# A change to a kernel

A Trainium2 kernel in raw Bass. Each change is traced through the code before it is run; then its result is given, and at the end why.

## The inputs

From the reference program:

~~~python
D_MODEL = 1024
BATCH = 1
SEQ = 512
DEPTH = 1
CHUNK = 64
N_META = 16
EPS = 1e-6
POOL_GROUPS = 4
POOL_WINDOWS = (2, 4, 8, 16)
POOL_WIDTH = D_MODEL // 4
POOL_GDIM = POOL_WIDTH // POOL_GROUPS
CONV_WIDTH = D_MODEL // 4
CONV_KSIZE = 31
FOX_HEADS = 8
FOX_HEAD_DIM = 64
FOX_WIDTH = FOX_HEADS * FOX_HEAD_DIM
Q_BLOCK = 128
N_BRANCH = 3
IN_SPLITS = (POOL_WIDTH, CONV_WIDTH, CONV_WIDTH, FOX_WIDTH, FOX_WIDTH, FOX_WIDTH, FOX_HEADS, N_BRANCH * D_MODEL)
N_IN = sum(IN_SPLITS)
N_GROUPS = 4
EXPERTS_PER_GROUP = 4
N_EXPERTS = N_GROUPS * EXPERTS_PER_GROUP
TOP_K = 2
EXPERT_HIDDEN = D_MODEL // 4
DEPTH_2 = 2
HEAD_DIM = 64
N_HEADS = D_MODEL // HEAD_DIM
A_KV_HEADS = 4
CMP_BLOCK = 32
CMP_STRIDE = 16
CMP_HIDDEN = 256
SEL_BLOCK = 64
N_SELECT = 16
WINDOW_A = 512
QUERY_BLOCK = 128
B_KV_HEADS = 2
WINDOW_B = 128
N_A_LAYERS = max(1, DEPTH_2 // 2)
D_FF = 2816
CONV_WIDTH_2 = 3
ROPE_THETA = 10000.0
NEG = -1e30
FORCE = 1e6
A_IN_COLS = sum(A_SPLIT)
def setup_inputs(seed=0):
    out = dict(first_inputs(seed))
    for name, value in second_inputs(seed + 1).items():
        if name != "x":
            out[name + "_2"] = value
    return out
def setup_inputs(seed=0):
    import zlib
    import numpy as np
    out = dict(_drawn_inputs(seed))
    spreads = {}
    factors = {'pool_b': 4.098,
     'conv_b': 4.715,
     'conv_ln_g': 3.561,
     'conv_ln_b': 4.772,
     'router_g_b': 3.297,
     'router_e_b': 8.0,
     'norm_attn_2': 7.506,
     'norm_ffn_2': 2.764,
     'kv_norm_2': 8.0,
     'b_sinks_2': 20.997,
     'ffn_conv_b_2': 2.81,
     'final_norm_2': 8.075}
    for name, (base, spread) in spreads.items():
        noise = np.random.default_rng([zlib.crc32(name.encode()), seed]).standard_normal(out[name].shape)
        drawn = base * np.exp(spread * noise) if base else spread * noise
        out[name] = jnp.asarray(drawn.astype(out[name].dtype))
    for name, factor in factors.items():
        out[name] = (out[name] * factor).astype(out[name].dtype)
    return out
~~~

## The kernel

This version passes the check below. Parts that the changes do not touch are left out, as marked.

~~~python
from contextlib import ExitStack
import numpy as np
import concourse.bass as bass
from concourse import mybir
F32 = mybir.dt.float32
F32R = mybir.dt.float32r
ALU = mybir.AluOpType
ACT = mybir.ActivationFunctionType
AX = mybir.AxisListType.X
P = 128
D = 1024
C = D // P
SEQ, META = 512, 16
T1, T2 = SEQ + META, SEQ
HALF = T1 // 2
QT = SEQ // P
HD = 64
EPS = 1e-6
NEG = -1e30
KC = 8
UNIT = KC * P
POOL_W, CONV_W, FOX_H, KS = 256, 256, 8, 31
FOX_W = FOX_H * HD
N_GRP, PER_GRP = 4, 4
N_EXP, EXP_HID = 16, 256
NH, A_G, B_G = 16, 4, 2
CMP_B, CMP_S, CMP_HID = 32, 16, 256
NC = SEQ // CMP_S - CMP_B // CMP_S + 1
WIN_B = 128
DFF = 2816
# ... lines 31 to 36 stand in the diff
         ("ffn0_in", 2 * FC), ("ffn0_out", 24),
         ("q3", 8), ("k3", 1), ("v3", 1), ("wo3", 8), ("ffn1_in", 2 * FC), ("ffn1_out", 24)]
U = {}
N_UNITS = 0
for _name, _count in PARTS:
    U[_name] = N_UNITS
    N_UNITS += _count
SLOTS = 4
AHEAD = 3
PICKS = 2
PAIRED = PICKS * SEQ
TILES = PAIRED // P
# ... lines 49 to 77 left out
R = {}
N_RES = 0
for _name, _count in STAGES:
    R[_name] = N_RES
    N_RES += _count
PAIRS = 4
STAGED = [("ot1", 4), ("merge", 48), ("wo1", 8), ("cmp", 2), ("rope2", 24), ("wo2", 8), ("ffn0_in", 2 * FC),
          ("ffn0_out", 8), ("q3", 16), ("k3", 2), ("wo3", 8), ("ffn1_in", 2 * FC), ("ffn1_out", 8)]
E0 = {}
N_EV = 0
for _name, _count in STAGED:
    E0[_name] = N_EV
    N_EV += _count
EV_SLOTS = 4
# ... lines 92 to 94 left out
ITEMS = {"fox": FOX_ITEMS, "nsa0": NSA_ITEMS, "nsa1": NSA_ITEMS, "swa": SWA_ITEMS}
CHUNKS = {"fox": 4, "nsa0": 4, "nsa1": 4, "swa": 8}
# ... lines 97 to 100 left out
MASKS = {"fox": 1, "nsa0": 1, "nsa1": 1, "swa": 1}
A0, Q0, O0, M0 = {}, {}, {}, {}
W0 = {"nsa0": 0, "nsa1": 4 * len(NSA_ITEMS), "swa": 8 * len(NSA_ITEMS)}
_a = _q = _o = _m = 0
for _name, _items in ITEMS.items():
    A0[_name], Q0[_name], O0[_name], M0[_name] = _a, _q, _o, _m
    _n = len(_items) * CHUNKS[_name]
    _a, _q, _m = _a + _n, _q + CHUNKS[_name], _m + _n * MASKS[_name]
# ... lines 109 to 115 stand in the diff
for _name, _count in ALONE:
    L0[_name] = N_ALONE
    N_ALONE += _count
X0 = {"n1": 0, "n2": C, "na0": 2 * C, "nf0": 3 * C, "na1": 4 * C, "kv": 5 * C, "nf_1": 6 * C}
HID0 = {"pool": 0, "conv": 2, "merge": 4, "ffn0": 12, "ffn1": 12 + FC}
SQ0 = {"n1": 0, "ln": C, "n2": C + 2, "nf1": 2 * C + 2, "nf0": 3 * C + 2, "na1": 4 * C + 2, "nf_1": 5 * C + 2, "nfin": 6 * C + 2}
SUMS = {"n1": 2, "ln": 2, "n2": 2, "nf1": 2, "nf0": 2, "na1": 2, "nf_1": 2, "nfin": 2}
S0 = {_name: sum(list(SUMS.values())[:_i]) for _i, _name in enumerate(SUMS)}
ADD0 = {_name: _i * (C - 2) for _i, _name in enumerate(("n1", "n2", "nf0", "na1", "nf_1", "nfin"))}
def split_before(m):
    if m < M_HID:
        return m
    step, u = divmod(m + 2, 6)
    return M_SPLIT * step - 1 + u - (u > M_HID) if m < M_UNITS - M_OUT else M_SPLIT * CELLS - 1 + (m == M_UNITS - 1) * 0
def split_unit(m):
    return m < M_UNITS and (m < M_HID or (m + 2) % 6 != M_HID if m < M_UNITS - M_OUT else m == M_UNITS - 1)
def hidden_done(c):
    return M_HID if c == 0 else 6 * c + 2
def output_done(c):
    return M_UNITS if c == CELLS - 1 else 6 * c + 10
def hidden_result(c):
    return R["cells"] + (2 * c - 1 if c else 0)
def output_result(c):
    return R["cells"] + (2 * c + 2 if c < CELLS - 1 else 2 * CELLS - 1)
ROPE0 = {"rope2": 1, "q3": 13, "k3": 21}
DONE0 = {"fg": 0, "ln": 1, "router": 3, "nf1": 4, "ffn0": 6, "ffn1": 6 + FC}
def build(nc, stream, experts, x_in, vecs_in, consts_in, invcnt_in, iota_in, out):
    with ExitStack() as ctx:
# ... lines 144 to 153 left out
        raw = sb("raw", [P, SLOTS, UNIT])
# ... lines 155 to 161 left out
        EV = sb("staged", [P, EV_SLOTS, 2 + T1])
# ... lines 163 to 182 left out
        def over(name, shape, dt=F32, at=None):
            size = 4
            for s in shape[1:]:
                size *= s
            start = cursor[0] if at is None else at
            if at is None:
                cursor[0] += -(-size // 32) * 32
            assert start + size <= end_bytes, (name, start + size, end_bytes)
            return nc.alloc_sbuf_tensor_at(name, shape, dt, offset=arena_at + start)
# ... lines 192 to 235 left out
        MARK = brief("marks", [P, QT, N_EXP])
        SOFAR = brief("marks_before", [P, QT + 1, N_EXP])
# ... lines 238 to 249 left out
        q2_at = cursor[0]
        Q2 = over("q2", [P, 8, SEQ])
        ks_at = cursor[0]
        KSEL = over("k_sel", [P, 2, SEQ])
        KWIN = over("k_win", [P, 2, SEQ])
        VSEL = over("v_sel", [P, QT, 2 * P])
        VWIN = over("v_win", [P, QT, 2 * P])
        KCMP = over("k_cmp", [P, 2, 32])
        VCMP = over("v_cmp", [P, A_G, HD])
        HIDC = over("cmp_hidden", [P, 2, A_G * NC])
        EO = over("kv_even_odd", [P, 4, 2, SEQ // 2])
# ... lines 261 to 269 stand in the diff
        V3 = over("v3", [P, QT, P])
        IDR = over("ident_r", [P, P], F32R)
        BANDR = over("band_r", [P, 2 * P], F32R)
        COSR = over("cos_over_root", [P, SEQ])
        SINR = over("sin_over_root", [P, SEQ])
        VFM = over("v_feature_major", [P, SEQ])
        PS = ctx.enter_context(nc.psum_tensor("psum", [P, 8, 512], F32))
        raw_loaded = [sem(f"raw_loaded{s}") for s in range(SLOTS)]
# ... lines 278 to 285 left out
        hi_split = sem("hi_split")
        split_ready = sem("split_ready")
        unit_used = sem("unit_used")
        lin_done = sem("lin_done")
        lin_free = sem("lin_free")
        ev_used = sem("ev_used")
# ... lines 292 to 306 left out
        dve_ready = sem("dve_ready")
# ... lines 308 to 344 left out
        def const(name, width=None, rows=P, start=0):
            a = C0[name] + start
            return consts[0:rows, a:a + (width if width else dict(CONSTS)[name])]
        def vec(name, i=0):
            return vecs[:, V0[name] + i:V0[name] + i + 1]
        ident = const("ident")
# ... lines 351 to 353 left out
        def pair(r):
            return PS[:, 2 * (r % PAIRS):2 * (r % PAIRS) + 2, :]
        def halves(ap):
            return ap.rearrange("p (a n) -> p a n", a=2)
        def staged(e, width, shift=2):
            return EV[:, e % EV_SLOTS, shift:shift + width]
# ... lines 360 to 374 left out
        def number(kind, i, n, per=1, count=A0):
# ... lines 376 to 386 left out
        def keys_of(kind, i, n):
# ... lines 388 to 390 left out
            if kind == "swa":
                first = max(t - 1, 0)
                return K3[:, first * P:(t + 1) * P], P * (t + 1 - first)
            gp, b = int(kind[3]), ITEMS[kind][n][2]
# ... lines 395 to 397 left out
        def key_tiles(kind, n):
# ... lines 399 to 401 left out
            if kind == "swa":
                first = max(t - 1, 0)
# ... lines 404 to 431 left out
        def out_place(kind, i, n):
            half, t = ITEMS[kind][n][0:2]
            first = 4 * int(kind[3]) if kind != "swa" else 0
# ... lines 435 to 450 left out
        def _(sp):
# ... lines 452 to 459 left out
            first = U["kc"] // SLOTS
            with sp.Fori(1, first) as i:
                for s in range(SLOTS):
                    sp.wait_ge(unit_used, i * SLOTS + (s + 1 - SLOTS))
                    sp.dma_start(raw[:, s, :], stream[i * SLOTS + s, :, :]).then_inc(raw_loaded[s], 16)
            for m in range(M_HID):
                sp.wait_ge(unit_used, U["kc"] + m + 1 - SLOTS)
                sp.dma_start(moe_slot("raw", m), experts[m, :, :]).then_inc(m_loaded[m], 16)
            sp.wait_ge(walk_ready, 1)
            sp.wait_ge(lin_done, L0["xt"] + 2 * QT)
# ... lines 470 to 478 left out
            for m in range(M_UNITS - M_OUT, M_UNITS):
                sp.wait_ge(m_used, m + 1 - M_SLOTS)
                sp.dma_start(moe_slot("raw", m % M_SLOTS), experts[6 * N_EXP + m - M_UNITS, :, :]).then_inc(m_loaded[m % M_SLOTS], 16)
            for s in range(SLOTS):
                sp.wait_ge(m_used, (M_UNITS - 1 - s) // M_SLOTS * M_SLOTS + s + 1)
                sp.dma_start(raw[:, s, :], stream[first * SLOTS + s, :, :]).then_inc(raw_loaded[s], 16)
            with sp.Fori(first + 1, N_UNITS // SLOTS) as i:
                for s in range(SLOTS):
                    sp.wait_ge(unit_used, i * SLOTS + (s + 1 - SLOTS))
                    sp.dma_start(raw[:, s, :], stream[i * SLOTS + s, :, :]).then_inc(raw_loaded[s], 16)
            for n in range(N_UNITS // SLOTS * SLOTS, N_UNITS):
                sp.wait_ge(unit_used, n + 1 - SLOTS)
                sp.dma_start(raw[:, n % SLOTS, :], stream[n, :, :]).then_inc(raw_loaded[n % SLOTS], 16)
# ... lines 492 to 496 left out
        def _(pool):
# ... lines 498 to 504 left out
            pool.wait_ge(lin_done, L0["gath"] + C)
            for k in range(TILES):
                pool.memset(Y[:, k, :], 0.0).then_inc(y_zeroed, 1)
            pool.wait_ge(lin_done, L0["scat"] + C)
            pool.memset(EV[:, :, 0:2], 0.0).then_inc(pads_zeroed, 1)
        @block.tensor
        def _(pe):
            def take_pair(r):
                if not isinstance(r, int) or r >= PAIRS:
                    pe.wait_ge(lin_free, r - (PAIRS - 1))
            def three(outs_, slot, k, moving, start, stop):
                for p, (wt, part) in enumerate(((w_hi, 0), (w_hi, 1), (w_lo, 0))):
                    for o, m in zip(outs_, moving):
                        last = pe.matmul(o, wt[:, slot, k * P:(k + 1) * P], m[part], start=start and p == 0, stop=stop and p == 2,
                                         skip_group_check=True)
                return last
            def moving_of(hi, lo, t):
                if t == T1:
                    return [(hi[:, 0:HALF], lo[:, 0:HALF]), (hi[:, HALF:T1], lo[:, HALF:T1])]
                return [(hi, lo)]
            def out_of(rslot, t):
                return [PS[:, 2 * rslot, 0:HALF], PS[:, 2 * rslot + 1, 0:HALF]] if t == T1 else [PS[:, 2 * rslot, :]]
            def unit(n, slot, r, rslot, t, src, ready=None, chunks=range(KC), first=True, last=True, ends=True):
                pe.wait_ge(split_ready, n + 1)
                if first:
                    take_pair(r)
                chunks = list(chunks)
                for j, k in enumerate(chunks):
                    if ready is not None:
                        pe.wait_ge(ready[0], ready[1] + (j + 1) * (ready[2] if len(ready) > 2 else 1))
                    hi, lo = src(j)
                    mm = three(out_of(rslot, t), slot, k, moving_of(hi, lo, t), first and j == 0, last and j == len(chunks) - 1)
                mm.then_inc(unit_used if ends else lin_done, 1)
            def two_units(n, r, t, src, ready):
                pe.wait_ge(split_ready, n + 2)
                take_pair(r)
                take_pair(r + 1)
                for k in range(KC):
                    pe.wait_ge(ready[0], ready[1] + k + 1)
                    hi, lo = src(k)
                    for u in range(2):
                        mm = three(out_of((r + u) % PAIRS, t), (n + u) % SLOTS, k, moving_of(hi, lo, t), k == 0, k == KC - 1)
                        if k == KC - 1:
                            mm.then_inc(unit_used, 1)
            def x_of(t):
                return lambda k: (XH[:, k, T1 - t:T1], XL[:, k, T1 - t:T1])
            def turn(r, source, t):
# ... lines 552 to 555 left out
                mm.then_inc(lin_done, 1)
            def token_units(n0, r0, count, t, src, spare0, scaled0=None):
                for x, (c, turned_) in enumerate(turning_order(count)):
                    r = r0 + x
                    if turned_:
                        if scaled0 is None:
                            pe.wait_ge(lin_free, r0 + turning_order(count).index((c, False)) + 1)
# ... lines 563 to 577 left out
            def rotate(e, r, width=T2):
                take_pair(r)
                pe.matmul(pair(r)[:, 0, 0:width], const("rot"), staged(e, width), start=True, stop=True).then_inc(lin_done, 1)
            def rope_chunks(n0, r0, e0, count, src, ready=None, summed=None):
                for c in range(count + 1):
# ... lines 583 to 590 left out
                    if c:
                        before = 2 * (c - 1) - (1 if c > 1 else 0)
                        pe.wait_ge(lin_free, r0 + before + 1)
                        rotate(e0 + before, r0 + 2 * c if c < count else r0 + 2 * count - 1)
            def attention(kind, results):
                body, depth, lag = len(ITEMS[kind]), DEPTH[kind], LAG[kind]
                nsa, fox = kind in ("nsa0", "nsa1"), kind == "fox"
                def step(i, n):
                    if exists(kind, i, n):
# ... lines 600 to 608 left out
                        if kind == "swa":
                            pe.matmul(scores(kind, n)[:, 0:keys], IDR[:, :], BANDR[:, 2 * P - keys:], start=True, stop=False,
                                      skip_group_check=True)
                        for c in range(0, keys, 512):
                            w = min(512, keys - c)
                            mm = pe.matmul(scores(kind, n)[:, c:c + w], q, k[:, c:c + w], start=kind != "swa", stop=kind != "fox",
                                           skip_group_check=kind in ("fox", "swa"))
# ... lines 616 to 635 left out
                    if exists(kind, i, n - lag - 1) and not (meta and exists(kind, i, n - lag)):
# ... lines 637 to 639 left out
                        if nsa and m % 3 == 0 and exists(kind, i, n - lag - 1 - 6):
                            pe.wait_ge(o_ready, at(i, body // 3, O0[kind] + (n - lag - 1) // 3 - 1))
                        if not nsa and exists(kind, i, n - lag - 3):
                            pe.wait_ge(o_ready, number(kind, i, n - lag - 2, 1, O0))
                        def output(c, m, j, first, last):
                            _, width, src, tile = key_tiles(kind, m)[j]
# ... lines 646 to 664 left out
            def turn_outputs(r0, count, ot, t):
                for c in range(count):
# ... lines 667 to 671 left out
                    mm.then_inc(lin_done, 1)
            def residual(name, t, src, ready):
                n0, r0 = U[name], R[name]
# ... lines 675 to 688 left out
            def hidden_of(part):
                return lambda k: (HIDH[:, (part * KC + k) * SEQ:(part * KC + k + 1) * SEQ],
                                  HIDL[:, (part * KC + k) * SEQ:(part * KC + k + 1) * SEQ])
            def ffn(layer, norm):
                n0, r0 = U[f"ffn{layer}_in"], R[f"ffn{layer}_in"]
                unit(n0, n0 % SLOTS, r0, r0 % PAIRS, T2, x_of(T2), (x_ready, X0[norm]))
                gathered_sum(norm, T2)
                for j in range(1, 4):
                    unit(n0 + j, (n0 + j) % SLOTS, r0 + j, (r0 + j) % PAIRS, T2, x_of(T2))
                with pe.Fori(1, FC // 2) as i:
                    for j in range(4):
                        unit(n0 + i * 4 + j, (n0 + j) % SLOTS, r0 + i * 4 + j, (r0 + j) % PAIRS, T2, x_of(T2))
                n0, r0 = U[f"ffn{layer}_out"], R[f"ffn{layer}_out"]
                with pe.Fori(0, 2) as i:
                    for j in range(4):
                        for part in range(3):
                            m = 3 * j + part
                            pe.wait_ge(hid_ready, HID0[f"ffn{layer}"] + min(FC, (part + 1) * KC))
                            unit(n0 + i * 12 + m, (n0 + m) % SLOTS, r0 + i * 4 + j, (r0 + j) % PAIRS, T2, hidden_of(part),
                                 chunks=range(min(KC, FC - part * KC)), first=part == 0, last=part == 2)
            pe.wait_ge(ones_loaded, 16)
            gathered_sum("n1", T1)
            r = R["in1"]
            two_units(U["pool"], r, T1, x_of(T1), (x_ready, X0["n1"]))
            for n in range(U["bv"], U["v1"]):
                unit(n, n % SLOTS, r + n - U["pool"], (r + n - U["pool"]) % PAIRS, T1, x_of(T1))
            for c in range(2):
                r = R["pool"] + c
                take_pair(r)
                pe.wait_ge(consts_loaded, 16)
                pe.wait_ge(dve_ready, c + 1)
# ... lines 720 to 722 left out
                mm.then_inc(lin_done, 1)
            token_units(U["v1"], R["v1"], 4, T1, x_of(T1), 4)
            take_pair(R["ln"])
            for c in range(2):
                pe.wait_ge(dve_ready, 3 + c)
# ... lines 728 to 730 left out
            mm.then_inc(lin_done, 1)
# ... lines 732 to 737 left out
            pe.wait_ge(dve_ready, 6)
            attention("fox", R["ot1"])
            turn_outputs(R["ot1"], 4, OT1[:, 1:QT + 1, :], T2)
            with pe.Fori(0, 4) as i:
                for m in range(2):
# ... lines 743 to 745 left out
                    pe.wait_ge(hid_ready, HID0["merge"])
                    pe.wait_ge(ev_used, E0["merge"])
# ... lines 748 to 757 left out
            for i in range(QT):
                for part, x in enumerate((XH, XL)):
# ... lines 760 to 764 left out
                    mm.then_inc(lin_done, 1)
            pe.wait_ge(dve_ready, 7)
            r = R["rank"]
            take_pair(r)
            pe.matmul(pair(r)[:, 0, 0:QT * N_EXP], const("before"), MARK[:, :, :].rearrange("p t e -> p (t e)"), start=True, stop=False,
                      skip_group_check=True)
            sofar = SOFAR[:, :, :].rearrange("p t e -> p (t e)")
            pe.matmul(pair(r)[:, 0, 0:QT * N_EXP], const("ones"), sofar[:, 0:QT * N_EXP], start=False, stop=True, skip_group_check=True)
            pe.matmul(pair(r)[:, 1, 0:N_EXP], const("ones"), sofar[:, QT * N_EXP:], start=True, stop=True).then_inc(lin_done, 1)
            pe.wait_ge(gat_ready, QT)
            pe.wait_ge(lin_free, R["rank"])
# ... lines 776 to 797 left out
            def cell_outputs(c):
# ... lines 799 to 804 left out
                for half in range(2):
                    mm = pe.matmul(pair(r)[:, half, :], HT[:, b, :], moe_slot("raw", s)[:, half * 512:(half + 1) * 512], start=True, stop=False,
                                   skip_group_check=True)
# ... lines 808 to 848 left out
            for c in range(2):
                spread(c, [TILES - 1]).then_inc(lin_done, 1)
            for c in range(2, C):
                take_pair(R["scat"] + c)
                spread(c, range(TILES)).then_inc(lin_done, 1)
            for c in range(2):
                n, r = U["kc"] + c, R["kc"] + c
                unit(n, n % SLOTS, r, r % PAIRS, T2, x_of(T2), None if c else (x_ready, X0["na0"]))
            take_pair(R["nf1"])
            pe.wait_ge(two_added, 2 * C - 1)
            for o, sums in enumerate((SQ[:, 0, 0:T2], TS[:, 2, 0:T2])):
                pe.matmul(pair(R["nf1"])[:, o, 0:T2], const("ones"), sums, start=True, stop=True).then_inc(sq_used, 1)
            for c in range(2):
# ... lines 862 to 896 stand in the diff
            attention("nsa1", R["wo2"])
            residual("wo2", T2, lambda k: (o_hi(k, T2), o_lo(k, T2)), (o_ready, O0["nsa0"], 2 * QT))
            ffn(0, "nf0")
            rope_chunks(U["q3"], R["q3"], E0["q3"], 8, x_of(T2), (x_ready, X0["na1"]), "na1")
            r = R["kv3"]
            pe.wait_ge(x_ready, X0["kv"] + C)
            for x, n in enumerate((U["k3"], U["v3"])):
                unit(n, n % SLOTS, r + x, (r + x) % PAIRS, T2, lambda k: (o_hi(k, T2), o_lo(k, T2)))
# ... lines 905 to 915 left out
        def _(act):
            moe_ahead = [True]
            def moe_high(m):
                if split_unit(m):
                    s = m % M_SLOTS
                    act.wait_ge(m_loaded[s], 16 * (m // M_SLOTS + 1))
                    act.activation(moe_slot("hi", s), moe_slot("raw", s), ACT.Copy).then_inc(mw_hi, 1)
            def high_weights(n, i=None, per=0):
                if i is None and n >= N_UNITS:
# ... lines 925 to 930 stand in the diff
                act.activation(w_hi[:, slot, :], raw[:, slot, :], ACT.Copy).then_inc(hi_split, 1)
            def by_unit(n):
                act.wait_ge(unit_used, n + 1)
            def alone(l):
                act.wait_ge(lin_done, l + 1)
            def result(rslot, t):
                return PS[:, 2 * rslot:2 * rslot + 2, 0:HALF] if t == T1 else PS[:, 2 * rslot, :]
            def shaped(ap, t):
                return halves(ap) if t == T1 else ap
            def evacuate(rslot, dst, t, func=ACT.Copy, **more):
                act.activation(shaped(dst, t), result(rslot, t), func, **more).then_inc(lin_free, 1)
            def stage(rslot, e, eslot, t, func=ACT.Copy, back=EV_SLOTS - 1, **more):
                if not isinstance(e, int) or e - back > 0:
                    act.wait_ge(ev_used, e - back)
                evacuate(rslot, EV[:, eslot, 2:2 + t], t, func, **more)
            def squares(stage_, src, ready, count=C):
                for c in range(count):
                    s = SQ0[stage_] + c
                    if ready is not None:
                        act.wait_ge(ready[0], ready[1] + c + 1)
# ... lines 951 to 962 left out
            def high_parts(count0, t, hi):
                for c in range(C):
                    act.wait_ge(y_ready, count0 + c + 1)
                    act.activation(hi(c), TS[:, c % 2, 0:t], ACT.Copy).then_inc(hi_ready, 1)
# ... lines 967 to 979 left out
            def stage_queries(kind, i, half):
# ... lines 981 to 985 left out
                act.activation(QSTAGE[rows, half, 0:q.shape[-1]], q[rows, :], ACT.Copy).then_inc(q_staged, 1)
            def attention(kind, following=None):
                body, depth, lag = len(ITEMS[kind]), DEPTH[kind], LAG[kind]
                extra = 1 if kind == "swa" else 0
                last = CHUNKS[kind] - 1
# ... lines 991 to 1043 left out
            def residual(name, t, norm, units=1, scaled=False):
                root_table()
                for c in range(C):
                    last = U[name] + units * c + units - 1
# ... lines 1048 to 1068 left out
            def rope_results(name, n0, count, scale_from, between=None):
                r0, e0 = R[name], E0[name]
# ... lines 1071 to 1212 left out
            def hidden_hi(c):
# ... lines 1214 to 1217 left out
                act.activation(HT[:, c % 2, :], tiles[:, 0:P], ACT.Copy).then_inc(ht_copied, 1)
                act.activation(HTH[:, c % 2, :], tiles[:, P:2 * P], ACT.Copy).then_inc(ht_hi, 1)
            def output_hi(k):
                act.wait_ge(y_added, k + N_EXP)
                act.activation(YH[:, k, :], Y[:, k, :], ACT.Copy).then_inc(y_hi, 1)
            cell_input(0)
            for c in range(CELLS):
# ... lines 1225 to 1234 left out
                if c == 0:
                    act.wait_ge(lin_free, R["slots"] + 1)
# ... lines 1237 to 1254 left out
            for c in range(C):
                act.wait_ge(lin_free, R["scat"] + c + 1)
# ... lines 1257 to 1260 left out
                act.activation(XH[:, c, META:T1], TS[:, c % 2, 0:T2], ACT.Copy).then_inc(hi_ready, 1)
            for c in range(4):
# ... lines 1263 to 1269 left out
                act.activation(EO[:, c, :, :], pair(r)[:, 0, :].rearrange("p (n a) -> p a n", a=2), ACT.Copy).then_inc(lin_free, 1)
                high_weights(U["kc"] + c + AHEAD)
            act.wait_ge(scaled, 6)
            for par in range(2):
                for g2 in range(2):
                    act.dma_start(PAIR[par * HD:(par + 1) * HD, :, g2, :], EO[g2 * HD:(g2 + 1) * HD, :, par, :])\
                       .then_inc(pairs_moved, 16)
            def keep_tok2(c, ps):
                tiles = ps[:, 0, :].rearrange("p (i n) -> p i n", i=QT)
                if c == 0:
                    act.activation(gate48[:, :, :], tiles[:, :, 0:3 * NH], ACT.Sigmoid).then_inc(lin_free, 1)
                else:
# ... lines 1282 to 1304 stand in the diff
            act.wait_ge(rope_ready, ROPE0["rope2"] + 4 + CHUNKS["nsa0"] + 1)
            stage_queries("nsa0", 0, 0)
            attention("nsa0", "nsa1")
            act.wait_ge(rope_ready, ROPE0["q3"])
            attention("nsa1")
            residual("wo2", T2, "nf0", scaled=True)
# ... lines 1311 to 1313 left out
            def kv_high(c):
                for x in kv_chunks(c):
                    act.wait_ge(y_ready, X0["kv"] + x + 1)
                    act.activation(o_hi(x, T2), TS[:, x % 2, 0:T2], ACT.Copy).then_inc(hi_ready, 1)
# ... lines 1318 to 1330 left out
            act.activation(V3[:, :, :], pair(r + 3)[:, 0, :].rearrange("p (i n) -> p i n", i=QT), ACT.Copy).then_inc(lin_free, 2)
# ... lines 1332 to 1337 left out
        def _(dve):
            steps = [0]
            moe_ahead = [True]
            def moe_low(m):
                if split_unit(m):
                    s = m % M_SLOTS
                    dve.wait_ge(mw_hi, split_before(m) + 1)
                    dve.tensor_tensor(moe_slot("lo", s), moe_slot("raw", s), moe_slot("hi", s).bitcast(F32), ALU.subtract).then_inc(m_ready, 1)
            def low_weights(n, i=None, per=0):
                if i is None and n >= N_UNITS:
# ... lines 1348 to 1353 stand in the diff
                dve.tensor_tensor(w_lo[:, slot, :], raw[:, slot, :], w_hi[:, slot, :].bitcast(F32), ALU.subtract)\
                   .then_inc(split_ready, 1)
            def then(ins):
                steps[0] = steps[0] + 1
                ins.then_inc(dve_step, 1)
                dve.wait_ge(dve_step, steps[0])
            def parts(src, hi, lo):
                then(dve.tensor_copy(hi, src))
                return dve.tensor_tensor(lo, src, hi.bitcast(F32), ALU.subtract)
# ... lines 1363 to 1365 left out
            def normed(gain, count0, t, hi, lo, used):
                if used:
                    dve.wait_ge(unit_used, used)
# ... lines 1369 to 1385 left out
            def residual(name, t, norm, gain=None, units=1):
                if gain:
                    dve.wait_ge(unit_used, U[name])
# ... lines 1389 to 1393 left out
                for c in range(C):
                    last = U[name] + units * c + units - 1
# ... lines 1396 to 1399 left out
                    dve.tensor_tensor(h, h, staged(E0[name] + c, t), ALU.add).then_inc(ev_used, 1)
                    if c >= 2:
                        add_squares(c - 1)
                    if gain:
                        x = X0[norm] + c
                        dve.wait_ge(ev_used, E0[name] + c + 1)
# ... lines 1406 to 1411 left out
            def attention(kind):
                body, lag = len(ITEMS[kind]), LAG[kind]
                nsa = kind in ("nsa0", "nsa1")
                late = lag + (2 if kind == "fox" else 3)
                def step(i, n):
                    if exists(kind, i, n - late):
# ... lines 1418 to 1426 left out
                        elif kind == "swa" or m % 3 == 2:
                            rows, col = out_place(kind, c, m)
                            per = len(ITEMS[kind]) if kind == "swa" else len(ITEMS[kind]) // 3
# ... lines 1430 to 1454 left out
                    if exists(kind, i, n):
                        per = MASKS[kind]
# ... lines 1457 to 1485 left out
            def rotated(stage_, n0, count, dest, cos, sin, between=None):
                r0, e0 = R[stage_], E0[stage_]
                for c in range(count):
                    low_weights(n0 + c + AHEAD)
                    at = 2 * c - (1 if c else 0)
# ... lines 1491 to 1501 left out
            def ffn(layer):
                n0, r0, e0 = U[f"ffn{layer}_in"], R[f"ffn{layer}_in"], E0[f"ffn{layer}_in"]
                w0 = V0[f"fw{layer}"]
                before, per = steps[0], 2 * 6
                dve.wait_ge(pads_zeroed, 8)
                with dve.Fori(0, FC // 2) as i:
                    steps[0] = i * per + before
                    for j in range(2):
                        for m in (2 * j, 2 * j + 1):
                            slot = (e0 + m) % EV_SLOTS
# ... lines 1512 to 1567 left out
            for c in range(2):
                y = sig[:, c, :]
                then(dve.tensor_scalar(y, glu[:, c, 0:T1], vec("conv_w", c * KS), vec("conv_b", c), ALU.mult, ALU.add))
                for k in range(1, KS):
                    ins = dve.scalar_tensor_tensor(out=y, in0=glu[:, c, k:k + T1], scalar=vec("conv_w", c * KS + k), in1=y,
# ... lines 1573 to 1690 left out
            for i in range(QT):
                ins = dve.tensor_tensor(SOFAR[:, i + 1, :], SOFAR[:, i, :], MARK[:, i, :], ALU.add)
# ... lines 1693 to 1738 left out
            slot = row("slot", TILES).unsqueeze(2).to_broadcast([P, TILES, N_EXP])
# ... lines 1740 to 1825 left out
            def next_input(c):
                if c:
                    add_both(c - 1)
                dve.wait_ge(lin_free, R["scat"] + c + 1)
# ... lines 1830 to 1845 left out
            for c in range(C):
                dve.wait_ge(lin_done, L0["scat"] + c + 1)
                dve.tensor_tensor(H[:, c, META:T1], H[:, c, META:T1], pair(R["scat"] + c)[:, 0, :], ALU.add).then_inc(lin_free, 1)
# ... lines 1849 to 1864 left out
            for c in range(4):
# ... lines 1866 to 1868 left out
                if c:
                    low_weights(U["kc"] + c + AHEAD)
            def over_roots(c):
                dve.wait_ge(lin_free, R["tok2"] + turning_order(5).index((c, False)) + 1)
                dve.tensor_tensor(spare(c, T2), spare(c, T2), both, ALU.mult).then_inc(scaled, 1)
# ... lines 1874 to 1884 stand in the diff
            normed_in_place("final1", root1, range(C // 2, C))
            then(dve.tensor_tensor(COSR2[:, :], const("cosq"), both, ALU.mult))
            then(dve.tensor_tensor(SINR2[:, :], const("sinq"), both, ALU.mult))
            over_roots(2)
            dve.wait_ge(lin_free, R["tok2"] + 3)
            for t in range(QT):
                g = gate48[:, t, 0:3 * NH:3]
                ins = dve.tensor_scalar(g, g, vec("cvalid", t), None, ALU.mult)
                then(ins)
# ... lines 1894 to 1915 stand in the diff
            dve.tensor_tensor(ta, k_, cosc, ALU.mult).then_inc(ev_used, 1)
            dve.tensor_tensor(tb, kr, sinc, ALU.mult).then_inc(ev_used, 1)
            dve.wait_ge(ev_used, E0["cmp"] + 2)
            dve.tensor_tensor(KCMP[:, :, 0:NC], ta, tb, ALU.add).then_inc(rope_ready, 1)
            rotated("rope2", U["ks"], 12, lambda c: KSEL[:, c, :] if c < 2 else KWIN[:, c - 2, :] if c < 4 else Q2[:, c - 4, :],
# ... lines 1921 to 1927 left out
            dve.tensor_tensor(COSR[:, :], const("cosq"), TS[:, 2, 0:T2], ALU.mult).then_inc(mask_ready, 1)
            dve.tensor_tensor(SINR[:, :], const("sinq"), TS[:, 2, 0:T2], ALU.mult).then_inc(mask_ready, 1)
            zero_other_heads()
            dve.tensor_copy(IDR[:, :], ident).then_inc(mask_ready, 1)
            dve.tensor_copy(BANDR[:, :], const("band")).then_inc(mask_ready, 1)
            dve.wait_ge(mask_ready, 2)
            dve.wait_ge(unit_used, U["q3"])
            def kv_input(c):
                for x in kv_chunks(c):
                    dve.wait_ge(rope_ready, ROPE0["q3"] + c + 1)
                    dve.wait_ge(x_ready, X0["kv"] + x)
                    dve.tensor_scalar(TS[:, x % 2, 0:T2], H[:, x, META:T1], vec("kv", x), None, ALU.mult).then_inc(y_ready, 1)
                    dve.wait_ge(hi_ready, X0["kv"] + x + 1)
# ... lines 1941 to 1943 left out
            dve.wait_ge(unit_used, U["v3"] + 1)
# ... lines 1945 to 1949 left out
            dve.tensor_tensor(TS[:, 0, 0:T2], staged(e, T2), COSR[:, :], ALU.mult).then_inc(ev_used, 1)
            dve.tensor_tensor(TS[:, 1, 0:T2], staged(e + 1, T2), SINR[:, :], ALU.mult).then_inc(ev_used, 1)
            dve.wait_ge(ev_used, e + 2)
# ... lines 1953 to 1959 left out
def units_of(w):
    rows, cols = w.shape
    w = w.reshape(rows // UNIT, KC, P, cols // P, P).transpose(3, 0, 2, 1, 4)
    return w.reshape(-1, P, UNIT)
# ... lines 1964 to 1967 left out
def lay_stream(a):
# ... lines 1969 to 1971 left out
    seq = [units_of(x) for x in (pool, bv, bg, padded(fg, P), q, v, k)]
    branch = units_of(np.concatenate([np.asarray(a[n])[0] for n in ("w_out_a", "w_out_b", "w_out_c")], axis=0))
    gate = units_of(gates).reshape(3, C, P, UNIT)
    seq.append(np.concatenate([gate, branch[None]], axis=0).transpose(1, 0, 2, 3).reshape(-1, P, UNIT))
    seq.append(units_of(np.asarray(a["w_o"])[0]))
    seq.append(units_of(padded(np.concatenate([np.asarray(a["router_g"])[0], np.asarray(a["router_e"])[0]], axis=1), P)))
    w = np.asarray(a["a_w_in_2"])[0]
    q, kc, vc, ks, vs, kw, vw, gl = np.split(w, np.cumsum([NH * HD] + [A_G * HD] * 6), axis=1)
# ... lines 1980 to 1986 stand in the diff
        w = units_of(np.asarray(a["ffn_w_in_2"])[layer]).reshape(2, FC, P, UNIT).transpose(1, 0, 2, 3).reshape(-1, P, UNIT)
        o = np.zeros((3 * UNIT, D), np.float32)
        o[:DFF] = np.asarray(a["ffn_w_out_2"])[layer]
        return [w, units_of(o)]
    seq += ffn(0)
    k, v = np.split(np.asarray(a["b_w_kv_2"]), 2, axis=1)
    q = np.asarray(a["b_w_q_2"])[0].reshape(D, B_G, 8, HD).transpose(0, 2, 1, 3).reshape(D, D)
    wo = np.asarray(a["b_w_out_2"])[0].reshape(B_G, 8, HD, D).transpose(1, 0, 2, 3).reshape(D, D)
# ... lines 1995 to 2027 left out
def lay_consts(a):
# ... lines 2029 to 2038 left out
    ends = np.arange(NC) * CMP_S + CMP_B - 1
# ... lines 2040 to 2050 left out
    w2k = np.zeros((P, 2, 2, P), f)
# ... lines 2052 to 2079 left out
~~~

## The check

Each version is built for the chip and then run in the instruction-level simulator with its race detector on. The run must end, and the outputs must be finite and agree with the reference within bounds. A version can fail by a data race, a semaphore race, a deadlock, NaN or inf, wrong values, a read of memory that it has not written, or a refusal by the build. The simulator fills memory that was never written with NaN and refuses most reads of bytes that still belong to an earlier tile.

## Change 1, to the kernel above

~~~diff
--- before.py
+++ after.py
@@ -31,6 +31,7 @@
 FC = DFF // P
 SCALE = HD ** -0.5
 CMP_UNITS = 8
+CMP_ROWS = A_G * NC
 PARTS = [("pool", 2), ("bv", 2), ("bg", 2), ("fg", 1), ("q1", 4), ("v1", 4), ("k1", 4),
          ("merge", 32), ("wo1", 8), ("router", 1),
          ("kc", 2), ("vc", 2), ("gl", 1), ("vs", 2), ("vw", 2), ("cmp", CMP_UNITS), ("ks", 2), ("kw", 2), ("q2", 8), ("wo2", 8),
@@ -109,7 +110,7 @@
     _o += _n // 3 if _items is NSA_ITEMS else _n
 def at(i, stride, base=0):
     return i * stride + base
-ALONE = [("pool", 2), ("v1", 4), ("ln", 1), ("ot1", 4), ("merge", 16), ("routerT", 1), ("xt", 2 * QT), ("rank", 1), ("gath", C), ("slots", 1), ("scat", C), ("tok2", 5), ("cmp", 3),
+ALONE = [("pool", 2), ("v1", 4), ("ln", 1), ("ot1", 4), ("merge", 16), ("routerT", 1), ("xt", 2 * QT), ("rank", 1), ("gath", C), ("slots", 1), ("scat", C), ("tok2", 5), ("cmp", 5),
          ("rope2", 12), ("q3", 8), ("k3", 1), ("v3", 1)]
 L0 = {}
 N_ALONE = 0
@@ -261,9 +262,9 @@
         PAIR = over("kv_pairs", [P, 4, 2, SEQ // 2])
         COSR2 = over("cos_over_roots", [P, SEQ])
         SINR2 = over("sin_over_roots", [P, SEQ])
-        BLK = over("cmp_blocks", [P, CMP_B // 2, A_G * NC], at=ks_at)
-        BLKH = over("cmp_blocks_hi", [P, CMP_B // 2, A_G * NC], F32R, at=q2_at)
-        BLKL = over("cmp_blocks_lo", [P, CMP_B // 2, A_G * NC], F32R, at=q2_at + CMP_B // 2 * A_G * NC * 4)
+        blk_bytes = CMP_B // 2 * CMP_ROWS * 4
+        BLK = [over("cmp_blocks_k", [P, CMP_B // 2, CMP_ROWS], at=ks_at), over("cmp_blocks_v", [P, CMP_B // 2, CMP_ROWS], at=q2_at)]
+        HIDT = over("cmp_hidden_rows", [P, 2, CMP_HID], at=q2_at + blk_bytes)
         cursor[0] = o_bytes
         Q3 = over("q3", [P, 8, SEQ])
         K3 = over("k3", [P, SEQ])
@@ -862,35 +863,48 @@
                 n, r = U["vc"] + c, R["vc"] + c
                 unit(n, n % SLOTS, r, r % PAIRS, T2, x_of(T2))
             token_units(U["gl"], R["tok2"], 5, T2, x_of(T2), 0, 6)
-            for kv in range(2):
-                pe.wait_ge(dve_ready, 8 + kv)
-                r = R["cmp"] + 3 * kv
-                for m in range(2):
-                    take_pair(r + m)
-                    for part in range(2):
-                        n = U["cmp"] + 4 * kv + 2 * m + part
-                        pe.wait_ge(split_ready, n + 1)
-                        for k in range(KC):
-                            b = part * KC + k
-                            mm = three([pair(r + m)[:, 0, 0:A_G * NC]], n % SLOTS, k, [(BLKH[:, b, :], BLKL[:, b, :])],
-                                       part == 0 and k == 0, part == 1 and k == KC - 1)
-                        mm.then_inc(unit_used, 1)
-                take_pair(r + 2)
-                pe.wait_ge(lin_free, r + 2)
-                if kv == 0:
-                    for gp in range(2):
-                        for odd in range(2):
-                            g = 2 * gp + odd
-                            for j in range(2):
-                                mm = pe.matmul(pair(r + 2)[:, 0, gp * NC:(gp + 1) * NC], const("w2k", P, start=(2 * j + odd) * P),
-                                               HIDC[:, j, g * NC:(g + 1) * NC], start=odd == 0 and j == 0, stop=odd == 1 and j == 1)
-                else:
-                    for g in range(A_G):
-                        for j in range(2):
-                            mm = pe.matmul(pair(r + 2)[0:NC, 0, g * HD:(g + 1) * HD], HIDC[:, j, g * NC:(g + 1) * NC],
-                                           const("w2v", HD, start=j * HD), start=j == 0, stop=j == 1)
+            def compress(kv, r, units):
+                for u in units:
+                    n = U["cmp"] + 4 * kv + u
+                    if u == 0:
+                        take_pair(r)
+                        pe.wait_ge(dve_ready, 8 + kv)
+                    pe.wait_ge(raw_loaded[n % SLOTS], 16 * (n // SLOTS + 1))
+                    for k in range(4):
+                        mm = pe.matmul(pair(r)[0:CMP_ROWS, 0, 0:CMP_HID], BLK[kv][:, 4 * u + k, :], raw[:, n % SLOTS, k * CMP_HID:(k + 1) * CMP_HID],
+                                       start=u == 0 and k == 0, stop=u == 3 and k == 3, skip_group_check=True)
+                    mm.then_inc(unit_used, 1)
+            def turn_compressed(kv, r, hidden):
+                take_pair(r)
+                pe.wait_ge(lin_free, hidden + 1)
+                for j in range(2):
+                    mm = pe.transpose(pair(r)[:, 0, j * CMP_ROWS:(j + 1) * CMP_ROWS], HIDT[0:CMP_ROWS, kv, j * P:(j + 1) * P], ident[0:CMP_ROWS, 0:CMP_ROWS])
                 mm.then_inc(lin_done, 1)
-            rotate(E0["cmp"], R["cmp"] + 6, 2 * NC)
+            r = R["cmp"]
+            compress(0, r, range(4))
+            compress(1, r + 3, range(2))
+            turn_compressed(0, r + 1, r)
+            compress(1, r + 3, range(2, 3))
+            take_pair(r + 2)
+            pe.wait_ge(lin_free, r + 2)
+            for gp in range(2):
+                for odd in range(2):
+                    g = 2 * gp + odd
+                    for j in range(2):
+                        mm = pe.matmul(pair(r + 2)[:, 0, gp * NC:(gp + 1) * NC], const("w2k", P, start=(2 * j + odd) * P),
+                                       HIDC[:, j, g * NC:(g + 1) * NC], start=odd == 0 and j == 0, stop=odd == 1 and j == 1)
+            mm.then_inc(lin_done, 1)
+            compress(1, r + 3, range(3, 4))
+            turn_compressed(1, r + 4, r + 3)
+            pe.wait_ge(lin_free, r + 3)
+            rotate(E0["cmp"], r + 5, 2 * NC)
+            take_pair(r + 6)
+            pe.wait_ge(lin_free, r + 5)
+            for g in range(A_G):
+                for j in range(2):
+                    mm = pe.matmul(pair(r + 6)[0:NC, 0, g * HD:(g + 1) * HD], HIDC[:, j, g * NC:(g + 1) * NC],
+                                   const("w2v", HD, start=j * HD), start=j == 0, stop=j == 1)
+            mm.then_inc(lin_done, 1)
             rope_chunks(U["ks"], R["rope2"], E0["rope2"], 12, x_of(T2))
             pe.wait_ge(rope_ready, ROPE0["rope2"] + 4)
             attention("nsa0", R["wo2"])
@@ -925,6 +939,9 @@
                     return
                 if i is None and n >= U["kc"] and moe_ahead[0]:
                     moe_high(n - U["kc"])
+                    return
+                if i is None and U["cmp"] <= n < U["cmp"] + CMP_UNITS:
+                    act.sem_inc(hi_split, 1)
                     return
                 slot, loads = n % SLOTS, 16 * (n // SLOTS + 1)
                 act.wait_ge(raw_loaded[slot], loads if i is None else i * (16 * per // SLOTS) + loads)
@@ -1282,23 +1299,29 @@
                     v, half = (VSEL, VWIN)[(c - 1) // 2], (c - 1) % 2
                     act.activation(v[:, :, half * P:(half + 1) * P], tiles, ACT.Copy).then_inc(lin_free, 1)
             token_results(U["gl"], R["tok2"], L0["tok2"], 5, T2, 0, keep_tok2)
-            for kv in range(2):
-                r = R["cmp"] + 3 * kv
-                for m in range(2):
-                    n = U["cmp"] + 4 * kv + 2 * m
-                    high_weights(n + AHEAD)
-                    by_unit(n + 1)
-                    act.activation(HIDC[:, m, :], pair(r + m)[:, 0, 0:A_G * NC], ACT.Gelu_apprx_tanh).then_inc(lin_free, 1)
-                    high_weights(n + 1 + AHEAD)
-                alone(L0["cmp"] + kv)
-                if kv == 0:
-                    act.wait_ge(ev_used, E0["cmp"])
-                    act.activation(staged(E0["cmp"], 2 * NC), pair(r + 2)[:, 0, 0:2 * NC], ACT.Copy).then_inc(lin_free, 1)
-                else:
-                    act.activation(VCMP[0:NC, :, :], pair(r + 2)[0:NC, 0, 0:A_G * HD].rearrange("p (g d) -> p g d", g=A_G), ACT.Copy)\
-                       .then_inc(lin_free, 1)
-            alone(L0["cmp"] + 2)
-            act.activation(staged(E0["cmp"] + 1, 2 * NC), pair(R["cmp"] + 6)[:, 0, 0:2 * NC], ACT.Copy).then_inc(lin_free, 1)
+            r = R["cmp"]
+            for m in range(CMP_UNITS - AHEAD):
+                high_weights(U["cmp"] + m + AHEAD)
+            def hidden_rows(kv, r):
+                by_unit(U["cmp"] + 4 * kv + 3)
+                act.activation(HIDT[0:CMP_ROWS, kv, :], pair(r)[0:CMP_ROWS, 0, 0:CMP_HID], ACT.Gelu_apprx_tanh).then_inc(lin_free, 1)
+            def hidden_turned(l, r):
+                alone(L0["cmp"] + l)
+                act.activation(HIDC[:, :, :].rearrange("p j n -> p (j n)"), pair(r)[:, 0, 0:2 * CMP_ROWS], ACT.Copy).then_inc(lin_free, 1)
+            hidden_rows(0, r)
+            hidden_turned(0, r + 1)
+            alone(L0["cmp"] + 1)
+            act.wait_ge(ev_used, E0["cmp"])
+            act.activation(staged(E0["cmp"], 2 * NC), pair(r + 2)[:, 0, 0:2 * NC], ACT.Copy).then_inc(lin_free, 1)
+            hidden_rows(1, r + 3)
+            hidden_turned(2, r + 4)
+            alone(L0["cmp"] + 3)
+            act.activation(staged(E0["cmp"] + 1, 2 * NC), pair(r + 5)[:, 0, 0:2 * NC], ACT.Copy).then_inc(lin_free, 1)
+            alone(L0["cmp"] + 4)
+            act.activation(VCMP[0:NC, :, :], pair(r + 6)[0:NC, 0, 0:A_G * HD].rearrange("p (g d) -> p g d", g=A_G), ACT.Copy)\
+               .then_inc(lin_free, 1)
+            for m in range(CMP_UNITS - AHEAD, CMP_UNITS):
+                high_weights(U["cmp"] + m + AHEAD)
             exp_table()
             rope_results("rope2", U["ks"], 12, 4)
             act.wait_ge(zeros_written, 5)
@@ -1348,6 +1371,10 @@
                     return
                 if i is None and n >= U["kc"] and moe_ahead[0]:
                     moe_low(n - U["kc"])
+                    return
+                if i is None and U["cmp"] <= n < U["cmp"] + CMP_UNITS:
+                    dve.wait_ge(hi_split, n + 1)
+                    dve.sem_inc(split_ready, 1)
                     return
                 slot = n % SLOTS
                 dve.wait_ge(hi_split, n + 1 if i is None else i * per + (n + 1))
@@ -1874,11 +1901,10 @@
                 low_weights(U["gl"] + c + AHEAD)
             def blocks(kv):
                 for b in range(CMP_B // 2):
-                    ins = dve.tensor_scalar(BLK[:, b, :].rearrange("p (g n) -> p g n", g=A_G),
+                    ins = dve.tensor_scalar(BLK[kv][:, b, :].rearrange("p (g n) -> p g n", g=A_G),
                                             PAIR[:, 2 * kv:2 * kv + 2, :, b:b + 8 * (NC - 1) + 1:8].rearrange("p q g n -> p (q g) n"),
                                             vec("cpos", kv * (CMP_B // 2) + b), None, ALU.add)
-                    if b == CMP_B // 2 - 1:
-                        then(ins)
+                ins.then_inc(dve_ready, 1)
             over_roots(0)
             normed_in_place("final1", root1, range(0, C // 2))
             over_roots(1)
@@ -1894,22 +1920,15 @@
             dve.wait_ge(pairs_moved, 64)
             blocks(0)
             over_roots(3)
-            parts(BLK[:, :, :], BLKH[:, :, :], BLKL[:, :, :]).then_inc(dve_ready, 1)
             over_roots(4)
-            low_weights(U["cmp"] + AHEAD)
-            dve.wait_ge(dve_ready, 8)
             blocks(1)
-            for m in range(1, 3):
-                low_weights(U["cmp"] + m + AHEAD)
-            dve.wait_ge(unit_used, U["cmp"] + 4)
-            parts(BLK[:, :, :], BLKH[:, :, :], BLKL[:, :, :]).then_inc(dve_ready, 1)
-            for m in range(3, 5):
+            for m in range(CMP_UNITS - AHEAD):
                 low_weights(U["cmp"] + m + AHEAD)
             dve.wait_ge(scaled, 11)
             zero_other_heads()
-            for m in range(5, CMP_UNITS):
+            for m in range(CMP_UNITS - AHEAD, CMP_UNITS):
                 low_weights(U["cmp"] + m + AHEAD)
-            dve.wait_ge(lin_free, R["cmp"] + 7)
+            dve.wait_ge(lin_free, R["cmp"] + 6)
             k_, kr = (staged(E0["cmp"] + x, 2 * NC).rearrange("p (g n) -> p g n", g=2) for x in range(2))
             cosc, sinc = (const(x).unsqueeze(1).to_broadcast([P, 2, NC]) for x in ("cosc", "sinc"))
             ta, tb = (TS[:, x, 0:2 * NC].rearrange("p (g n) -> p g n", g=2) for x in range(2))
@@ -1980,7 +1999,7 @@
     q = q.reshape(D, 2, 2, 4, HD).transpose(0, 1, 3, 2, 4).reshape(D, D)
     seq += [units_of(x) for x in (kc, vc, padded(gl, P), vs, vw)]
     c1 = np.asarray(a["a_cmp_w1_2"])[0]
-    seq += [units_of(c1[0]), units_of(c1[1])]
+    seq.append(c1.reshape(2 * 4, 4, P, CMP_HID).transpose(0, 2, 1, 3).reshape(CMP_UNITS, P, UNIT))
     wo = np.asarray(a["a_w_out_2"])[0].reshape(2, 2, 4, HD, D).transpose(0, 2, 1, 3, 4).reshape(D, D)
     seq += [units_of(x) for x in (ks, kw, q, wo)]
     def ffn(layer):
~~~

### Trace

1. Hunks in order.
- `CMP_ROWS = A_G * NC`: NC = 32 - 2 + 1 = 31, so 124.
- ALONE "cmp" goes 3→5, altering `L0` and the `lin_done` numbering.
- SBUF: `BLKH`/`BLKL` go; `BLK` becomes two fp32 buffers (at `ks_at` and `q2_at`), and `HIDT` is new behind the second.
- PE: hi/lo compression becomes fp32 matmuls with `BLK` stationary and `raw` moving, then transposes. Result order changes over R["cmp"]..+6; `raw_loaded`, `dve_ready`, `lin_free`, `lin_done` and `unit_used` are touched.
- ACT `high_weights`: `sem_inc(hi_split)` for the cmp units.
- ACT: new evacuations into `HIDT`, `HIDC`, staged, `VCMP`.
- DVE `low_weights`: a wait on `hi_split`, then `sem_inc(split_ready)`.
- DVE: `blocks` increments `dve_ready` itself; `parts` and two waits go; final wait is R+6.
- `lay_stream`: new order for w1.

2. Space. One block buffer is 16·124·4 = 7936 bytes. KSEL plus KWIN hold 2·4096 = 8192, so `BLK[0]` ends before VSEL. In Q2 (8·512·4 = 16384), `BLK[1]` takes 0..7936 and `HIDT` 2·256·4 = 2048 more, to 9984. Neither crosses into another live buffer of this stage.

3. Weight layout. `units_of(c1[0])` needed a 2-D matrix, of 32·64 = 2048 rows by 256. The new reshape `(8, 4, 128, 256)` puts row (4u+k)·128+p of branch kv in unit 4kv+u. After `transpose(0, 2, 1, 3)`, partition p holds k·256+hidden, exactly 1024 elements. PE pairs `BLK[kv][:, 4 * u + k, :]` with `raw[..., k*256:(k+1)*256]`: unit 0 blocks 0..3, unit 3 blocks 12..15. The contraction matches.

4. Operand legality. The stationary operand is [128,124] fp32, the moving one [128,256], the output [124,256] in one bank from partition 0. The Trainium skill's PSUM page allows 512 fp32 columns of one bank per matmul. Start is u=0,k=0 and stop u=3,k=3. For kv=1 the group at r+3 stays open while r+1 and r+2 are written; does another start clear its bits? pair(r+3) is a different pair of banks from r+1, r+2 and from r+4 (= pair r). The r+4 start happens after the group stopped anyway. No.

5. Transposes. `HIDT[0:124, kv, j*128..]` is [124,128], identity [124,124], output [128,124] fp32 at columns 0..123 and 124..247. The second may clear bits, but nothing accumulates afterwards, and data survive. ACT copies 248 columns into `HIDC` as `p (j n)`, the old layout. Shapes agree.

6. `lin_free` by hand, r = R["cmp"]. ACT evacuates: hidden 0 (r), turned 0 (r+1), staged (r+2), hidden 1 (r+3), turned 1 (r+4), staged+1 (r+5), VCMP (r+6): seven, as R had before (3·2+1).
- `turn_compressed(0, r+1, r)` waits r+1: HIDT row 0 written.
- w2k waits r+2: HIDC written.
- `turn_compressed(1, r+4, r+3)` waits r+4: HIDT row 1 written.
- `rotate` needs the staged copy, so r+3: waited.
- w2v waits r+5: second HIDC written.
- Reuse: `take_pair(r+4)` needs r+1, r+5 needs r+2, r+6 needs r+3.
DVE's wait of r+6 covers r+5, the second staged value. All counts hold.

7. `lin_done`: turn 0, w2k, turn 1, rotate, w2v are L0+0..4. ACT uses `hidden_turned(0)`, alone +1, `hidden_turned(2)`, alone +3, alone +4. Is HIDC overwritten while w2k reads it? `alone(L0["cmp"] + 1)` precedes `hidden_turned(2)`. That closes it.

8. `unit_used`: PE issues units cmp+0..3, +4,+5, +6, +7, in order, one increment each. `hidden_rows` waits cmp+4 and cmp+8. SP refills slot n%4 only after `unit_used` reaches n+1, so raw is not overwritten under PE. PE's own `raw_loaded` wait, 16·(n//4+1), is the threshold ACT used (`loads`). No further DMA on that semaphore can be issued until this unit is used.

9. DVE's `blocks`. `then(ins)` and the wait on `dve_ready` 8 go, but they guarded `parts`, which is removed, and the single BLK, now double. The dropped `unit_used` cmp+4 wait guarded rewriting BLKH. PE waited 7 before, and the last instruction of each `blocks` brings 8 and 9. DVE is strict FIFO by the skill's tensor engine page. Later writers of KSEL and Q2 are in `rotated`, which follows the R+6 wait; r+4's hidden rows came after unit cmp+7, so all BLK reads are over, and turn 1 has finished reading HIDT because r+5 and r+4 are evacuated. `zero_other_heads` is left out, so its target cannot be checked.

10. Can it deadlock? ACT emits `hi_split` for cmp+0..2 in `token_results`, and cmp+3..7 before `hidden_rows`. DVE's cmp+3..7 follow `blocks(1)`, and PE needs only 8 and 9 from DVE. The last three high parts (ks0..) come after VCMP, and DVE waits for them before its R+6 wait. ACT needs nothing from DVE there beyond `ev_used` E0["cmp"], already earned. Beyond 8 and 9, PE reaches w2v without DVE. There is no cycle.

11. `hi_split` and `split_ready` totals: eight `sem_inc` each replace eight instruction increments, so `split_ready` at ks0 still counts cmp+8+1. Now order: vw1 is unit gl+4, and cmp0 is gl+5. Can the bare `sem_inc` for cmp0 land before the Copy or subtract of vw1 finishes? The PSUM page says a sequencer-only increment can fire while earlier engine work is in flight. On DVE the `low_weights` calls for vw1 and cmp0 are in `over_roots(1)` and `over_roots(2)`; besides the wait on `hi_split` cmp+1, two `then(...)` calls stand between them, and each waits for DVE's own later instruction. PE's wait of `split_ready` ≥ gl+5 for vw1 is then not met early. On ACT the two calls lie in `token_results`, whose body is left out. Whether `sem_inc` is such a sequencer instruction or goes down the engine queue is not stated by the skill. This remains an open exposure, not a proved one.

12. Same question at the other end: ks0's instruction increments come after the bare ones in program order, and cannot precede them. Among cmp0..7 themselves nothing is read from `w_hi` or `w_lo`. The exposure is only at vw1.

13. Weighing. Space, layout, result slots, `lin_done`, `unit_used` and the buffer lifetimes close on printed lines. The riskiest new access is PE reading `raw` directly, closed by `pe.wait_ge(raw_loaded[n % SLOTS], 16 * (n // SLOTS + 1))` and SP's `unit_used` wait. The one live fault candidate is the bare increment overtaking vw1, a semaphore race if it is dispatched apart from the engine. The forecast is a pass, with that race as the main alternative.

Verdict before the run: it passes the check (chance of passing: 62 in 100).

### Result

The version failed with a semaphore race.

~~~text
SemaphoreRace: Activation (I-10853) increments semaphore 115:hi_split from 69 to 70 and is not ordered after DVE (I-15313)'s wait for it >= 68, which can be met by Activation (I-10844) (incremented it to 68) and also by this update: on hardware the wait may pass after either.
~~~

## Trying a fix

Step 11 found it. Activation's I-10853, 69 to 70, is the bare `hi_split` increment of cmp0 (unit 69); DVE's wait for 68 is vw0's, met by I-10844. Each bare increment must follow all earlier ones; the DVE's `split_ready` increment gets the same wait.

~~~diff
--- before.py
+++ after.py
@@ -942,4 +942,5 @@
                     return
                 if i is None and U["cmp"] <= n < U["cmp"] + CMP_UNITS:
+                    act.wait_ge(hi_split, n)
                     act.sem_inc(hi_split, 1)
                     return
@@ -1375,4 +1376,5 @@
                 if i is None and U["cmp"] <= n < U["cmp"] + CMP_UNITS:
                     dve.wait_ge(hi_split, n + 1)
+                    dve.wait_ge(split_ready, n)
                     dve.sem_inc(split_ready, 1)
                     return
~~~

Before the bare increment of unit n, each engine waits until its own semaphore holds n, so the increments of units 0 to n-1 have landed and an earlier wait cannot be met by the bare one. Both waits need only work issued earlier on the same engine, so no cycle arises, and every total stays. The remaining risk is a second fault behind this one, in the reordered compression or in the left-out `zero_other_heads`. Chance of passing: 80 in 100.

The patched version passed the check.

The run shows that the reported race is gone and that the check finds no second fault; the patched version was not run on a chip. The reported race is on `hi_split`, so `act.wait_ge(hi_split, n)` is the line that answers it; `dve.wait_ge(split_ready, n)` is on a count that the message does not name. The claim that the Activation wait needs only work issued earlier rests partly on `token_results`, whose body is left out; the run, which ended, bears it out. It cures the fault and keeps every total. The `split_ready` hunk was not tested alone. "Each bare increment must follow all earlier ones" is too strong: following the wait is also safe. By the same rule, one wait before cmp0 in each function would do (not run), since the later bare increments follow it in order on the same sequencer.

## Why change 1 failed

The deciding rule is from the Trainium skill's PSUM page: sem ops run on the sequencer, which waits only for earlier instructions to be dispatched. Before the change, every count sat on its own Copy or subtract, in a strict FIFO engine.

A chip can be harmed too: `w_lo` for unit 67 could be formed from stale high parts (not run).

The trace in hindsight. Step 11 reached the mechanism, then left it open: "Whether `sem_inc` is such a sequencer instruction or goes down the engine queue is not stated by the skill." The PSUM page lists "nop, sem ops" as sequencer-only, so the question was settled, and step 13 should have forecast a failure by this race instead of a pass.

Step 12's "The exposure is only at vw1" is false. The semaphore carries a running count, so one early increment can stand in for any unfinished earlier one. The wait in the message belongs to vw0, unit 67. Summing the `PARTS` counts and setting 68 equal to `n + 1` shows it. Step 13 repeats the error when it names only "the bare increment overtaking vw1".

Step 10's "There is no cycle" rules out only a deadlock, and step 11's equal totals compare only final counts; neither shows which instruction can supply a count early.

To carry over. When a change replaces an increment attached to engine work by a bare `sem_inc` on the same running count, check every earlier wait on that count: the bare one can fire while earlier engine work is in flight and fill in for it.
